# A change to a kernel

A Trainium2 kernel in raw Bass. Each change is traced through the code before it is run; then its result is given, and at the end why.

## The inputs

From the reference program:

~~~python
D_MODEL = 1024
BATCH = 1
SEQ = 256
DEPTH = 1
HEAD_DIM = 64
ROPE_DIM = HEAD_DIM // 4
ROPE_THETA = 500000.0
Q_BLOCK = 128
EPS = 1e-6
NEG_INF = -1e30
FORCED_SCORE = 1e6
NSA_HEADS = 8
NSA_KV_HEADS = 2
NSA_GROUP = NSA_HEADS // NSA_KV_HEADS
CMP_LEN = 32
CMP_STRIDE = 16
CMP_HIDDEN = 128
SLC_BLOCK = 64
SLC_TOPN = 8
WINDOW = 512
DSA_HEADS = 8
KV_LORA = 128
NOPE_DIM = HEAD_DIM - ROPE_DIM
IDX_HEADS = 8
IDX_DIM = 64
IDX_TOPK_MAX = 256
D_FF = ((8 * D_MODEL + 3 * 256 - 1) // (3 * 256)) * 256
IN_SPLITS = (NSA_HEADS * HEAD_DIM,) + (NSA_KV_HEADS * HEAD_DIM,) * 6 + (
    3 * NSA_HEADS, DSA_HEADS * HEAD_DIM, KV_LORA, ROPE_DIM, IDX_HEADS * IDX_DIM, IDX_DIM, IDX_HEADS)
IN_WIDTH = sum(IN_SPLITS)
GRID_W = 64
CTX_LEN = 256
CHUNK = 64
GLA_HEADS = 4
GLA_DK = 64
GLA_DV = 128
GLA_GATE_RANK = 16
GLA_GATE_TAU = 16.0
RET_HEADS = 4
RET_DK = 128
RET_DV = 128
RET_GAMMA_EXP0 = 5
ROPE_BASE = 10000.0
N_EXPERTS = 16
EC_CAPACITY_FACTOR = 2
EXPERT_FF = 1408
N_ADA = 6
def setup_inputs(seed=0):
    out = dict(first_inputs(seed))
    for name, value in second_inputs(seed + 1).items():
        if name != "x":
            out[name + "_2"] = value
    return out
def setup_inputs(seed=0):
    import zlib
    import numpy as np
    out = dict(_drawn_inputs(seed))
    spreads = {}
    factors = {'g_post_mix': 2.863,
     'g_post_ffn': 3.322,
     'cmp_pe': 2.953,
     'cmp_b1': 8.0,
     'cmp_b2': 8.0,
     'g_kv_norm': 3.778,
     'norm1_w_2': 5.189,
     'gla_gate_b_2': 5.672,
     'gla_norm_w_2': 8.0,
     'ret_norm_w_2': 8.0,
     'norm2_w_2': 5.898}
    for name, (base, spread) in spreads.items():
        noise = np.random.default_rng([zlib.crc32(name.encode()), seed]).standard_normal(out[name].shape)
        drawn = base * np.exp(spread * noise) if base else spread * noise
        out[name] = jnp.asarray(drawn.astype(out[name].dtype))
    for name, factor in factors.items():
        out[name] = (out[name] * factor).astype(out[name].dtype)
    return out
~~~

## The kernel

This version passes the check below. Parts that the changes do not touch are left out, as marked.

~~~python
import math
import numpy as np
import concourse.bass as bass
from concourse import mybir
from contextlib import ExitStack
F32 = mybir.dt.float32
U32 = mybir.dt.uint32
R32 = mybir.dt.float32r
ALU = mybir.AluOpType
ACT = mybir.ActivationFunctionType
AX = mybir.AxisListType
# ... lines 12 to 21 stand in the diff
Z_COLS = (1024, 1056)
# ... lines 23 to 27 left out
    for g, (_, w) in enumerate(groups):
# ... lines 29 to 32 left out
DENSE = {"in1": (G_IN1, 8), "out1": (G_OUT, 8), "gu": (G_GU, 8), "dn": (G_OUT, 22), "in2": (G_IN2, 8), "out2": (G_OUT, 8)}
PLAN = {k: dense_plan(*v) for k, v in DENSE.items()}
PLAN_CTX = dense_plan(G_CTX, 8)
def weave(done, counts, needs, main, turns):
    out = []
    while any(done[k] < counts[k] for k in main):
        for k in turns:
            if done[k] < counts[k] and all(done[a] >= n for a, n in needs.get((k, done[k]), ())):
                out.append(k)
                done[k] += 1
    return out
def schedules():
    n = {"p": 3, "f": 40, "0": 18, "1": 18, "i": 24, "d": 7, "c": 14}
    done = dict.fromkeys(n, 0)
    att = weave(done, n, {}, "p", "fp")
    needs = {}
# ... lines 49 to 54 left out
    att += "f" * (n["f"] - done["f"])
    n = {"u": 8, "n": 5}
# ... lines 57 to 67 stand in the diff
def const_table():
# ... lines 69 to 99 left out
    al, bl = a % 64, b % 64
# ... lines 101 to 110 left out
    tt = np.stack([p, p + 128], axis=1)
# ... lines 112 to 117 left out
        at, parts = 0, []
# ... lines 119 to 130 left out
PO = {}
_at = 0
for _n, _w in PCOLS:
    PO[_n] = (_at, _w)
# ... lines 135 to 149 left out
    def sig(self, name, *index):
        engine, lane, *event = name.split()
        key = f"{engine}_{lane}"
        if key not in self.sems:
            self.sems[key] = self.make(f"s_{key}")
        n = self.count[key] = self.count.get(key, 0) + 1
        if event:
            if self.dry:
                assert (name, *index) not in self.value, (name, index)
                self.value[(name, *index)] = n
            assert self.value[(name, *index)] == n, (name, index)
        self.latest[engine] = (self.sems[key], n)
        return self.sems[key], 1
    def at(self, name, *index):
        if self.dry:
            return None, 0
        engine, lane, _ = name.split()
        return self.sems[f"{engine}_{lane}"], self.value[(name, *index)]
# ... lines 168 to 172 left out
    def wait_ge(self, s, v):
        if s is not None and self.met.get(id(s), 0) < v:
            self.met[id(s)] = v
            self.e.wait_ge(s, v)
class Dry:
    def then_inc(self, s, n):
        return self
    def wait_ge(self, s, v):
        pass
# ... lines 182 to 189 left out
def build(nc, D, out, coff):
    ctx = ExitStack()
    with ctx:
# ... lines 193 to 197 left out
        sig, at, prev = book.sig, book.at, book.prev
        ncst = D["consts"].shape[1]
        CT = sb("CT", ncst)
        PT = sb("PT", NPAR)
# ... lines 202 to 207 left out
        ring = sb("ring", NRING)
        arena = sb("arena", ARENA)
        PS = ctx.enter_context(nc.psum_tensor("PS", [128, 8, 512], F32))
        PSF = PS[:, :, :].rearrange("p b n -> p (b n)")
        Xv = X[:, :].rearrange("p (t d) -> p t d", t=2)
        top = [0]
        places = {}
        def al(n):
            o = top[0]
            top[0] += n
            assert top[0] <= ARENA, (top[0], ARENA)
            v = arena[:, o:o + n]
            places[id(v)] = (v, arenaR[:, o:o + n])
            return v
        def rnd(v):
            return places[id(v)][1]
        def two(v):
            return v.rearrange("p (t d) -> p t d", t=2)
        mods2, mc2, affs2, lg = al(2048), al(64), al(48), al(8)
# ... lines 227 to 232 left out
        top[0] = at_start
        pr = al(2 * 2544)
# ... lines 235 to 237 left out
        top[0] = top_pr
        QT, DQT, IQT = al(1024), al(1024), al(1024)
# ... lines 240 to 251 left out
        top[0] = at_start
        Y1, s21, st2 = al(2048), al(8), al(4)
        Y1v = two(Y1)
        top[0] = top_pr
        HH2, gq = al(2048), al(1024)
        SG, SR = arena[:, ARENA - 2048:ARENA - 1024], arena[:, ARENA - 1024:ARENA]
        top[0] = base
        GU, th = al(22 * 256), al(512)
# ... lines 260 to 266 left out
        top[0] = base_c
        Y2, s22, GUH = al(2048), al(8), al(5632)
        Y2v = two(Y2)
        top[0] = bottom2
        hT2 = al(2048)
# ... lines 272 to 274 left out
        junk3, st3 = al(2048), al(4)
        top[0] = base2
        pj = al(2 * 3616)
        pjv = two(pj)
        pjg = al(1024)
        GW2, GBr2 = pjg[:, 0:512], pjg[:, 512:1024]
        OG, OR = pjv[:, :, 512:1024], pjv[:, :, 1568:2080]
# ... lines 282 to 295 stand in the diff
        top[0] = base2
        junkf, st4, YE, AF, s4, AT, m8, MK, RKN = al(2048), al(4), al(4096), al(32), al(8), al(256), al(8), al(32), al(32)
# ... lines 298 to 301 left out
        def C(name, lo=0, hi=None):
            late, o, w = coff[name]
            return (CT2 if late else CT)[:, o + lo:o + (w if hi is None else hi)]
        def PR(name, lo=0, hi=None):
            o, w = PO[name]
# ... lines 307 to 312 stand in the diff
        sinA = C("sinA").rearrange("p (t c) -> p t c", t=2).unsqueeze(2)
        once = {k: sem(f"s_{k}") for k in ("c1", "x", "consts", "par", "ga1m", "ga1f", "ga2m", "ga2f", "b2v", "x2", "gqm", "gqf",
                                           "ctx", "gw", "rlog", "gateb", "consts2", "gw2", "gateb2", "gnorm", "fin", "out")}
        def loaded(name):
            return once[name], 16
# ... lines 318 to 321 left out
        SRC, ORDER = {}, []
# ... lines 323 to 325 left out
        def want_ada(n):
            u = n % 24
            want("ada", n, (D["w_ada"] if n < 24 else D["w_ada_2"])[u], SLOT)
        def want_dense(S, i):
            g, k0, kk = PLAN[S][i]
            n = kk * DENSE[S][0][g][1]
            want(S, i, D["w_" + S][i][:, 0:n], n)
        n_ada = 0
        for n_ada in range(8):
# ... lines 335 to 338 left out
        n_ada = 8
# ... lines 340 to 353 left out
        for k in FFN:
# ... lines 355 to 360 left out
                want("ctx", i, D["w_ctx"][i][:, 0:n], n)
# ... lines 362 to 374 stand in the diff
        for grp in range(4):
            for x, (f0, fw) in enumerate(THIRD):
# ... lines 377 to 381 left out
        for S in PLAN:
            for i in range(len(PLAN[S])):
                HIGH[S, i] = len(HIGH)
# ... lines 385 to 395 stand in the diff
            BEFORE[k] = [holder[x] for x in range(s, s + m) if holder[x] is not None]
            for x in range(s, s + m):
                holder[x] = k
        def slot(name, i):
            s, n = PLACE[name, i]
            w = SRC[name, i][1]
            return Slot(ring[:, s * SLOT:s * SLOT + w], ringR[:, s * SLOT:s * SLOT + w], (s_ring[s], 16 * n))
        def high(S, i):
            o = (NRAW + HIGH[S, i] % NHIGH) * SLOT
# ... lines 405 to 410 stand in the diff
                return at("pe cmp mm", i)
# ... lines 412 to 416 left out
        def out_ready(S, g, t):
            last = max(i for i, x in enumerate(PLAN[S]) if x[0] == g)
# ... lines 419 to 424 stand in the diff
            cact, parts = (cact1, ada_parts) if n < 24 else (cact2, ada_parts) if n < 32 else (cact3, ada_parts3)
            return cact.rearrange("p (k m) -> p k m", k=8), parts[:, 256 * (n % 2):256 * (n % 2) + 256]
# ... lines 427 to 433 left out
        def tensor(e):
            w = Waits(e)
            mm = e.matmul
# ... lines 437 to 468 stand in the diff
                    b = banks[k // 2 % len(banks)]
                    w.wait_ge(*at(f"v {S} x0"))
                    w.wait_ge(*at(f"a {S} x1"))
                    for f in free(k):
                        w.wait_ge(*f)
                    for j in (k, k + 1):
                        for t in range(2):
                            i = tr(PS[:, b, 256 * (j % 2) + 128 * t:256 * (j % 2) + 128 * t + 128], two(junk)[:, t, 128 * j:128 * j + 128])
                    i.then_inc(*sig(f"pe {S} tr", k))
                    yield
            def dense(S, xh, xl, bank, free):
                groups, nk = DENSE[S]
                for n, (g, k0, kk) in enumerate(PLAN[S]):
                    wc = groups[g][1]
# ... lines 483 to 730 left out
                def free(g, t):
                    return [at("v nf h", 6), at("a nf h", 4)] if g < 2 else [at("v gu gn", g - 2, t)]
                d = dense("gu", tile(rnd(HH3)), tile(rnd(hT)), lambda g, t: 2 * (g % 2) + t, free)
# ... lines 734 to 740 left out
            def context():
# ... lines 742 to 776 left out
                L, KW = two(CX[:, 0:1024]), CX[:, 1024:2048].rearrange("p (d t n) -> p d t n", d=2, t=2)
# ... lines 778 to 821 left out
            lanes = {"g": ffn(), "c": context()}
            for k in FFN:
# ... lines 824 to 871 stand in the diff
# ... lines 872 to 884 left out
                for d in range(2):
                    for t in range(2):
                        w.wait_ge(*at("v gla ke", 7))
                        w.wait_ge(*at("a gla qs", 7))
                        if d:
                            w.wait_ge(*at("v gla pm", 0, t))
                        for h in range(4):
# ... lines 892 to 899 stand in the diff
                        for d in range(2):
                            w.wait_ge(*at("v gla pm", 1, 1))
                            i = mm(PS[:, 4 + t, 128 * h:128 * h + 128], PM[d][:, 512 * t + 128 * h:512 * t + 128 * h + 128],
                                   pjv[:, t, 512 + 128 * h:640 + 128 * h], start=first, stop=False, skip_group_check=True)
                            first = False
# ... lines 905 to 922 left out
                for k in range(4):
# ... lines 924 to 929 left out
                    if k % 2:
                        i.then_inc(*sig("pe gla ot", k // 2))
# ... lines 932 to 937 stand in the diff
                    for k in range(4):
# ... lines 939 to 946 stand in the diff
                            i.then_inc(*sig("pe ret tr", n, k // 2))
                yield
                for h in range(4):
# ... lines 950 to 958 left out
                    w.wait_ge(*at("v ret pr", h))
# ... lines 960 to 965 stand in the diff
                            mm(PS[:, b, 0:128], p[:, 256 * j + 128 * t:256 * j + 128 * t + 128], pjv[:, j, 2592 + 128 * h:2720 + 128 * h], start=j == 0, stop=j == 1)
                        mm(PS[:, b, 128:384], RQT[:, 256 * h + 128 * t:256 * h + 128 * t + 128], SR[:, 256 * h:256 * h + 256], start=True, stop=True).then_inc(*sig("pe ret o", h, t))
                    yield
                yield
                for k in range(4):
# ... lines 971 to 976 left out
# ... lines 977 to 988 stand in the diff
                pass
# ... lines 990 to 1082 left out
        def vector(e):
            w = Waits(e)
            tt, ts, cp = e.tensor_tensor, e.tensor_scalar, e.tensor_copy
            def stt(o, a, s, b, o0, o1):
                return e.scalar_tensor_tensor(out=o, in0=a, scalar=s, in1=b, op0=o0, op1=o1)
            def chain():
                w.wait_ge(*prev("v"))
            def silu(name, cols, cact, th):
                ov = cact.rearrange("p (k m) -> p k m", k=8)
                m = 32 // len(cols)
                for n, c in enumerate(cols):
                    t8 = th[:, 8 * n:8 * n + 8]
                    w.wait_ge(*at(f"a {name} th", n))
                    stt(t8, t8, 1.0, PR(c), ALU.add, ALU.mult).then_inc(*sig(f"v {name} th", n))
                    chain()
# ... lines 1098 to 1121 stand in the diff
                stt(dst[:, 0:8], mv[:, base_ + 8:base_ + 16, which], 1.0, g, ALU.add, ALU.mult)
                cp(dst[:, 8:16], mv[:, base_:base_ + 8, which]).then_inc(*sig(f"v {S} affine"))
            def norm(S, src, junk, st, banks, aff, dst):
# ... lines 1125 to 1138 left out
            def halves(S, j, hi, lo):
                chain()
                cp(hi, lo[0]).then_inc(*sig(f"v {S} xh", j))
                chain()
                tt(lo[1], lo[0], hi, ALU.subtract).then_inc(*sig(f"v {S} xl", j))
            def pieces(x, o):
                return x[:, o:o + 512], rnd(x)[:, o:o + 512]
            def low(S, n):
                if n < len(PLAN[S]):
                    s = slot(S, n)
                    w.wait_ge(*s.ready)
                    w.wait_ge(*at(f"a {S} hi", n))
                    tt(s.viewr, s.view, high(S, n), ALU.subtract).then_inc(*sig(f"v {S} lo", n))
            def group_end(S, n):
                g, k0, kk = PLAN[S][n]
                return g if k0 + kk == DENSE[S][1] else None
# ... lines 1155 to 1487 left out
            def log_sigmoid(S, dst, x, u):
                chain()
                stt(u, x, -1.0, x, ALU.mult, ALU.max).then_inc(*sig(f"v {S} abs"))
                w.wait_ge(*at(f"a {S} ln"))
                return stt(dst, x, 0.0, u, ALU.min, ALU.subtract)
# ... lines 1493 to 1575 left out
            for t in range(2):
                post("dn", t, Y2v, s22, mods[:, 1024:2048])
# ... lines 1578 to 1584 stand in the diff
            chain()
            for j in range(4):
                cp(rnd(HH4)[:, 512 * j:512 * j + 512], hT2[:, 512 * j:512 * j + 512]).then_inc(*sig("v in2 xh", j))
            w.wait_ge(*at("pe in2 z"))
            chain()
            for j in range(4):
# ... lines 1591 to 1603 stand in the diff
                w.wait_ge(*at("g ret gate", n))
                for t in range(2):
                    for h in range(4):
                        o = O[:, t, 128 * h:128 * h + 128]
# ... lines 1608 to 1633 stand in the diff
                    for t in range(2):
                        w.wait_ge(*at("a gla kn", n))
                        tt(KN[:, d, t, :], EK[n % 2][:, 0:256], pjv[:, t, 256:512], ALU.mult).then_inc(*sig("v gla kn", n))
# ... lines 1637 to 1690 left out
                cp(hT2[:, 0:512], PS[:, 0, :]).then_inc(*sig("v gla ot"))
                yield
            def retention():
# ... lines 1694 to 1704 stand in the diff
                        tt(tv[:, 0], x1, cb, ALU.mult)
# ... lines 1706 to 1739 left out
                for t in range(2):
# ... lines 1741 to 1744 left out
                    ts(sv[:, 0, t, :], sv[:, 0, t, :], 1.0 / 128, None, ALU.mult).then_inc(*sig("v ret"))
                    chain()
                    tt(o4, o4, sv[:, 0, t, :].unsqueeze(2).broadcast_to([128, 4, 128]), ALU.subtract).then_inc(*sig("v ret mean", t))
# ... lines 1748 to 1765 stand in the diff
                w.wait_ge(*out_ready("out2", 1, t))
# ... lines 1767 to 1841 left out
        def scalar(e):
# ... lines 1843 to 1846 left out
            def chain():
                w.wait_ge(*prev("a"))
# ... lines 1849 to 1860 stand in the diff
            def norm(S, src, junk, st, banks, aff, dst, free=()):
# ... lines 1862 to 1868 left out
                for k in range(0, 8, 2):
                    if k % 4 == 0:
# ... lines 1871 to 1874 left out
                        else:
                            for j in (k, k + 1):
                                i = act(dst[:, 256 * j:256 * j + 256], PS[:, b, 256 * (j % 2):256 * (j % 2) + 256], ACT.Identity,
                                        scale=aff[:, j:j + 1], bias=aff[:, 8 + j:9 + j])
                            i.then_inc(*sig(f"a {S} h", k))
                    yield
            def top_half(S, n):
                if n < len(PLAN[S]):
                    s = slot(S, n)
                    w.wait_ge(*s.ready)
                    if high_before[S, n] is not None:
                        w.wait_ge(*used(*high_before[S, n]))
                    act(high(S, n), s.view, ACT.Copy).then_inc(*sig(f"a {S} hi", n))
            def group_end(S, n):
                g, k0, kk = PLAN[S][n]
                return g if k0 + kk == DENSE[S][1] else None
# ... lines 1891 to 2061 left out
            def log_sigmoid(S, u):
                w.wait_ge(*at(f"v {S} abs"))
                act(u, u, ACT.Exp, scale=-1.0).then_inc(*sig(f"a {S} exp"))
                chain()
                act(u, u, ACT.Ln, bias=1.0).then_inc(*sig(f"a {S} ln"))
            def context():
# ... lines 2068 to 2093 left out
                KW = CX[:, 1024:2048].rearrange("p (d t n) -> p d t n", d=2, t=2)
# ... lines 2095 to 2112 left out
            lanes = {"g": ffn(), "c": context()}
# ... lines 2114 to 2127 left out
            w.wait_ge(*at("v ctx pre", 1))
# ... lines 2129 to 2149 stand in the diff
                    w.wait_ge(*ready[t])
                    for h in range(4):
                        chain()
# ... lines 2153 to 2165 stand in the diff
                for d in range(2):
# ... lines 2167 to 2187 left out
                yield
# ... lines 2189 to 2199 stand in the diff
                for h in range(4):
                    act(DM[:, 512 * h:512 * h + 512], C("Rm"), ACT.Exp, scale=lg[:, 4 + h:5 + h])
                    act(TH[:, 512 * h:512 * h + 512], C("Rp"), ACT.Exp, scale=lg[:, h:h + 1]).then_inc(*sig("a ret dm", h))
                yield
                yield
# ... lines 2205 to 2212 stand in the diff
                        w.wait_ge(*at("v ret ga"))
                        act(GAr, GAr, ACT.Exp).then_inc(*sig("a ret ga"))
                    yield
                    yield
                    yield
# ... lines 2218 to 2231 stand in the diff
            for t in range(2):
# ... lines 2233 to 2260 left out
        def gpsimd(e):
            w = Waits(e)
            def chain():
                w.wait_ge(*prev("g"))
# ... lines 2265 to 2289 left out
            for h in range(4):
                dm, t_ = DM[:, 512 * h:512 * h + 512], TH[:, 512 * h:512 * h + 512]
                w.wait_ge(*at("a ret dm", h))
                e.tensor_tensor(dm, dm, t_, ALU.mult).then_inc(*sig("g ret"))
# ... lines 2294 to 2299 stand in the diff
                    th_, gg = TH[:, 512 * (2 * n + t):512 * (2 * n + t) + 512], pjv[:, t, c0:c0 + 512]
                    w.wait_ge(*at("a ret th", n, t))
                    e.tensor_scalar(th_, th_, 0.5, 0.5, ALU.mult, ALU.add).then_inc(*sig("g ret"))
                    chain()
                    e.tensor_tensor(gg, gg, th_, ALU.mult).then_inc(*sig("g ret"))
# ... lines 2305 to 2314 stand in the diff
            w.wait_ge(*at("a nr sq", 1))
# ... lines 2316 to 2319 left out
        def sync(e):
            w = Waits(e)
            for k in ORDER:
                s, _ = PLACE[k]
# ... lines 2324 to 2354 left out
        c0, n = groups[g]
# ... lines 2356 to 2361 left out
    I = {k: np.asarray(v) for k, v in I.items()}
# ... lines 2363 to 2374 left out
    gate, up = I["w_gate_up"][0][:, 0:2816], I["w_gate_up"][0][:, 2816:]
    gu = [x[:, f:f + 256] for f in range(0, 2816, 256) for x in (gate, up)]
# ... lines 2377 to 2436 left out
~~~

## The check

Each version is built for the chip and then run in the instruction-level simulator with its race detector on. The run must end, and the outputs must be finite and agree with the reference within bounds. A version can fail by a data race, a semaphore race, a deadlock, NaN or inf, wrong values, a read of memory that it has not written, or a refusal by the build. The simulator fills memory that was never written with NaN and refuses most reads of bytes that still belong to an earlier tile.

## Change 1, to the kernel above

~~~diff
--- before.py
+++ after.py
@@ -12,10 +12,11 @@
 SLOT = 2048
 NRAW = 9
 NHIGH = 3
+KEPT = 4
 EPS = 1e-6
 NEG = -1e30
 G_IN1 = [(0, 512), (512, 512), (1024, 512), (1536, 512), (2048, 496)]
-G_IN2 = [(0, 512), (512, 512), (1056, 512), (1568, 512), (2080, 512), (2592, 512), (3104, 512)]
+G_IN2 = [(0, 512), (1568, 512), (2080, 512), (512, 512), (2592, 512), (3104, 512), (1056, 512)]
 G_CTX = [(256, 256), (512, 512), (2080, 512), (2592, 512)]
 G_GU = [(512 * g, 512) for g in range(11)]
 G_OUT = [(0, 512), (512, 512)]
@@ -57,11 +58,10 @@
     nf = list("un") + ["u"] * 7 + ["n"] * 4
     n = {"g": 23, "c": 22}
     ffn = weave(dict.fromkeys(n, 0), n, {}, "gc", "gc")
-    n2 = list("un") + ["u"] * 9 + ["n"] * 4
-    n = {"f": 22, "g": 17, "r": 17}
-    done = dict.fromkeys(n, 0)
-    gla = weave(done, n, {}, "gr", "fgr")
-    gla += "f" * (n["f"] - done["f"])
+    n2 = list("uuunuuuunnnn") + ["u"] * 10
+    n = {"w": 14, "g": 16, "r": 17, "t": 2}
+    needs = {("g", 1): [("w", 3)], ("g", 10): [("w", 9)], ("r", 0): [("w", 6)], ("r", 5): [("w", 11)], ("t", 0): [("w", 12)], ("t", 1): [("w", 14)]}
+    gla = weave(dict.fromkeys(n, 0), n, needs, "wgrt", "wgrt")
     return att, nf, ffn, n2, gla
 ATT, NF, FFN, N2, GLA = schedules()
 LATE = ("Mf", "Mb", "mskf", "mskb", "Rp", "Rm", "cosR", "sinR", "H4")
@@ -282,14 +282,16 @@
         after_pj = top[0]
         HH4 = al(2048)
         top[0] = after_pj
-        RQT, RKT = al(1024), al(1024)
+        top[0] = after_pj + 2048
         SGN = [al(32), al(32)]
         KEf = al(2048)
         Lf, QEf, QS, GAr = al(1024), al(1024), al(64), al(16)
         GZx = al(256)
         assert top[0] <= ARENA - 2048
-        scr = ring[:, NRAW * SLOT:(NRAW + NHIGH) * SLOT]
-        TH, DM, tmpG, gn = scr[:, 0:2048], scr[:, 2048:4096], scr[:, 4096:5120], scr[:, 5120:6144]
+        scr = ring[:, KEPT * SLOT:NRAW * SLOT]
+        TH, DM, RQT, RKT = scr[:, 0:2048], scr[:, 2048:4096], scr[:, 4096:5120], scr[:, 5120:6144]
+        gqT, gkT, PM1, tmpG = scr[:, 6144:6656], scr[:, 6656:7168], scr[:, 7168:8192], scr[:, 8192:9216]
+        EK = [scr[:, 9216:9728], scr[:, 9728:10240]]
         top[0] = after_pj + 2048
         Y3, HH5, HH6 = al(2048), al(1024), al(1024)
         Y3v = two(Y3)
@@ -307,6 +309,7 @@
             return PT[:, o + lo:o + (w if hi is None else hi)]
         ada_parts3, cact3, th3 = PR("wuk"), PR("wuv", 0, 256), PR("wuv", 256, 272)
         GWc, GBrc = PR("wuk"), PR("wuv")
+        gn = PT[:, PO["wuk"][0]:PO["wuk"][0] + 1024]
         GZW = PR("wz").rearrange("p (k n) -> p k n", k=8)
         ident = C("ident")
         cosA = C("cosA").rearrange("p (t c) -> p t c", t=2).unsqueeze(2)
@@ -362,13 +365,13 @@
             seen[k] += 1
         for i in range(len(PLAN["dn"])):
             want_dense("dn", i)
-        for j in range(5):
+        for j in range(16):
             want_ada(n_ada + j)
-        n_ada += 5
-        for i in range(len(PLAN["in2"])):
+            if j in (2, 4):
+                want_dense("in2", j // 2 - 1)
+        first_in2 = len(ORDER)
+        for i in range(2, len(PLAN["in2"])):
             want_dense("in2", i)
-        for j in range(11):
-            want_ada(n_ada + j)
         for i in range(len(PLAN["out2"])):
             want_dense("out2", i)
         first_moe = len(ORDER)
@@ -385,11 +388,18 @@
         high_before = {}
         for (S, i), j in HIGH.items():
             high_before[S, i] = next((k for k, v in HIGH.items() if v == j - NHIGH), None)
+        turn = {k: n + (20 if k in (("in2", 0), ("in2", 1)) else 0) for n, k in enumerate(ORDER)}
         PLACE, BEFORE, uses, holder = {}, {}, [0] * (NRAW + NHIGH), [None] * (NRAW + NHIGH)
         for k, j in HIGH.items():
             holder[NRAW + j % NHIGH] = k
         for n, k in enumerate(ORDER):
-            s = n % NRAW if n < first_moe else 2 * ((n - first_moe + (first_moe % NRAW + 1) // 2) % ((NRAW + NHIGH) // 2))
+            if n == first_moe:
+                for x in range(KEPT, NRAW):
+                    holder[x] = ("mixer", None)
+            if n < first_moe:
+                s = min(range(NRAW if n < first_in2 else KEPT), key=lambda x: -1 if holder[x] is None else turn[holder[x]])
+            else:
+                s = (4, 6, 2, 0, 8, 10)[(n - first_moe) % 6]
             m = 1 if n < first_moe else 2
             uses[s] += 1
             PLACE[k] = (s, uses[s])
@@ -405,6 +415,8 @@
             g, k0, kk = PLAN[S][i]
             return ringR[:, o:o + kk * DENSE[S][0][g][1]]
         def used(name, i):
+            if name == "mixer":
+                return at("pe ret ot", 1)
             if name == "ada":
                 return at("pe ada mm", i)
             if name == "w1c":
@@ -419,6 +431,8 @@
             return at(f"pe {S} slot", last) if t else at(f"pe {S} t0", g)
         def tile(x):
             return lambda k, t: x[:, 256 * k + 128 * t:256 * k + 128 * t + 128]
+        def ada_bank(n):
+            return 6 if n > 31 and n % 2 == 0 else 7
         def ada_names(n):
             return ("ada1", "ba1", mc, mods) if n < 24 else ("ada2" if n < 32 else "ada3", "ba2", mc2, mods2)
         def ada_bufs(n):
@@ -437,32 +451,43 @@
             def tr(o, i):
                 k = i.shape[0]
                 return e.transpose(o, i, ident[0:k, 0:k])
-            def ada(n):
+            def ada_mm(n):
                 name = ada_names(n)[0]
-                cact, part = ada_bufs(n)
-                s = slot("ada", n)
+                cact, _ = ada_bufs(n)
+                s, b = slot("ada", n), ada_bank(n)
                 wv = s.view.rearrange("p (k n) -> p k n", k=8)
                 w.wait_ge(*s.ready)
                 w.wait_ge(*at(f"v {name} cact"))
                 if n:
-                    w.wait_ge(*at("v ada out", n - 1))
+                    w.wait_ge(*at("v ada out", n - 1 if n < 33 else n - 2))
                 for k in range(8):
                     j = k % 4
-                    i = mm(PS[32 * j:32 * j + 32, 7, 0:256], cact[:, k, :], wv[:, k, :], start=k < 4, stop=k >= 4, tile_position=(0, 32 * j))
+                    i = mm(PS[32 * j:32 * j + 32, b, 0:256], cact[:, k, :], wv[:, k, :], start=k < 4, stop=k >= 4, tile_position=(0, 32 * j))
                 i.then_inc(*sig("pe ada mm", n))
-                yield
+            def ada_out(n):
+                _, part = ada_bufs(n)
+                b = ada_bank(n)
                 w.wait_ge(*loaded("consts"))
                 w.wait_ge(*at("a ada acc", n))
                 if ada_row(n) is not None:
-                    i = mm(PS[:, 7, 256:512], C("selb"), part, start=True, stop=True)
+                    i = mm(PS[:, b, 256:512], C("selb"), part, start=True, stop=True)
                 else:
                     for c in range(2):
-                        i = mm(PS[:, 7, 256 + 2 * c:258 + 2 * c], part[:, 128 * c:128 * c + 128], C("selc"), start=True, stop=True)
+                        i = mm(PS[:, b, 256 + 2 * c:258 + 2 * c], part[:, 128 * c:128 * c + 128], C("selc"), start=True, stop=True)
                 i.then_inc(*sig("pe ada out", n))
-                yield
             def adas(first, last):
                 for n in range(first, last):
-                    yield from ada(n)
+                    ada_mm(n)
+                    yield
+                    ada_out(n)
+                    yield
+            def adas_ahead(first, last):
+                for n in range(first, last + 1):
+                    if n < last:
+                        ada_mm(n)
+                    if n > first:
+                        ada_out(n - 1)
+                    yield
             def norm(S, junk, banks, free):
                 yield
                 for k in range(0, 8, 2):
@@ -824,48 +849,49 @@
                 next(lanes[k])
             for _ in dense("dn", tile(rnd(GUH)), tile(rnd(GU)), lambda g, t: 2 * t + g, lambda g, t: [at("v gu gn", 10, 0), at("v gu gn", 10, 1)]):
                 pass
-            lanes = {"u": adas(32, 37), "n": norm("n2", junk3, (4, 5, 6), lambda k: [at("a gu gt", 10), at("a ctx sr", 3), at("v ctx sr", 2)] if k < 6 else [at("a n2 h", 0)])}
+            lanes = {"u": adas_ahead(32, 48), "n": norm("n2", junk3, (4, 5), lambda k: [at("a gu gt", 10), at("a ctx sr", 3), at("v ctx sr", 2)] if k < 4 else [at("a n2 h", 0) if k == 4 else at("v n2 h", 2)])}
             for k in N2:
                 next(lanes[k])
             w.wait_ge(*at("v n2 h", 6))
             w.wait_ge(*at("a n2 h", 4))
+            w.wait_ge(*at("v ada out", 46))
             for k in range(8):
                 i = mm(PS[0:32, 6, 0:256], GZW[:, k, :], hT2[:, 256 * k:256 * k + 256], start=k == 0, stop=k == 7)
             i.then_inc(*sig("pe in2 z"))
-            for _ in dense("in2", tile(rnd(HH4)), tile(rnd(hT2)), lambda g, t: 2 * (g % 2) + t,
-                           lambda g, t: [at("v dn y", 0), at("v dn y", 1)] if g < 2 else [at("v in2 ev" if t else "a in2 ev", g - 2)]):
-                pass
+            def w_in2():
+                def free(g, t):
+                    if g:
+                        return [at("v in2 ev" if t else "a in2 ev", g - 1)]
+                    return [at("v ada out", 47) if t else at("v dn y", 1)]
+                yield from dense("in2", tile(rnd(HH4)), tile(rnd(hT2)), lambda g, t: 7 if t else 2, free)
             def gla():
-                gqT, gkT = hT2[:, 0:512], hT2[:, 512:1024]
+                w.wait_ge(*loaded("gw2"))
+                w.wait_ge(*at("v in2 z"))
+                w.wait_ge(*at("v dn y", 1))
+                for t in range(2):
+                    mm(PS[:, t, :], GZx[0:32, 128 * t:128 * t + 128], GW2[0:32, :], start=True, stop=True).then_inc(*sig("pe gla pre", t))
+                yield
                 w.wait_ge(*loaded("consts2"))
                 w.wait_ge(*at("a in2 ev", 0))
                 w.wait_ge(*at("v in2 ev", 0))
-                w.wait_ge(*at("a in2 ev", 6))
-                w.wait_ge(*at("v in2 ev", 6))
+                w.wait_ge(*at("v gla pre", 1))
                 for n, c0 in enumerate((0, 256)):
                     for k in range(2):
                         for t in range(2):
                             i = tr(PS[:, n, 256 * k + 128 * t:256 * k + 128 * t + 128], pjv[:, t, c0 + 128 * k:c0 + 128 * k + 128])
                     i.then_inc(*sig("pe gla qk", n))
                 yield
-                yield
-                w.wait_ge(*loaded("gw2"))
-                w.wait_ge(*at("v in2 z"))
-                for t in range(2):
-                    w.wait_ge(*at("v gla gq"))
-                    w.wait_ge(*at("a gla gk"))
-                    mm(PS[:, t, :], GZx[0:32, 128 * t:128 * t + 128], GW2[0:32, :], start=True, stop=True).then_inc(*sig("pe gla pre", t))
-                yield
                 L = two(Lf)
                 KN = pjv[:, :, 0:512].rearrange("p t (d n) -> p d t n", d=2)
                 KE = KEf.rearrange("p (d h t) -> p d h t", d=2, h=4)
                 QE = QEf.rearrange("p (d c t) -> p d c t", d=2, c=2)
-                PM = [Lf, hT2[:, 0:1024]]
+                PM = [Lf, PM1]
                 n = 0
                 for d in range(2):
                     M = C("Mf") if d == 0 else C("Mb")
                     for t in range(2):
                         w.wait_ge(*at("v gla L"))
+                        w.wait_ge(*(at("a gla gk") if n else at("v gla gq")))
                         if n > 1:
                             w.wait_ge(*at("a gla kn", n - 2))
                         mm(PS[:, n % 2, 0:256], M, L[:, t, 256 * d:256 * d + 256], start=True, stop=True).then_inc(*sig("pe gla kn", n))
@@ -892,8 +918,8 @@
                             i = mm(PS[:, t, 128 * h:128 * h + 128], KE[:, d, h, 128 * t:128 * t + 128], QE[:, d, h // 2, 128 * t:128 * t + 128], start=True, stop=True)
                         i.then_inc(*sig("pe gla sc", d, t))
                     yield
-                w.wait_ge(*at("v n2 h", 6))
-                w.wait_ge(*at("a n2 h", 4))
+                w.wait_ge(*at("a in2 ev", 3))
+                w.wait_ge(*at("v in2 ev", 3))
                 for t in range(2):
                     first = True
                     for h in range(4):
@@ -932,6 +958,8 @@
                 yield
             def retention():
                 yield
+                w.wait_ge(*at("v dn y", 1))
+                w.wait_ge(*at("v in2 z"))
                 yield
                 for n, c0 in enumerate((1568, 2080)):
                     w.wait_ge(*at("v ret ro", 1, 1))
@@ -939,8 +967,6 @@
                         b = 3 if k < 2 else 6
                         if n and k % 2 == 0:
                             w.wait_ge(*(at("v ret tr", 0) if k == 0 else at("a ret tr", 0)))
-                        elif k % 2 == 0:
-                            w.wait_ge(*(at("v in2 z") if k else at("v in2 ev", 5)))
                         for t in range(2):
                             i = tr(PS[:, b, 256 * (k % 2) + 128 * t:256 * (k % 2) + 128 * t + 128], pjv[:, t, c0 + 128 * k:c0 + 128 * k + 128])
                         if k % 2:
@@ -960,6 +986,8 @@
                     p = pjv[:, h % 2, 2080:2592]
                     for t in range(2):
                         b = 6 if t else 3
+                        w.wait_ge(*at("a in2 ev", 4))
+                        w.wait_ge(*at("v in2 ev", 4))
                         if h and t:
                             w.wait_ge(*at("v ret o", h - 1, 1))
                         for j in range(2):
@@ -977,12 +1005,14 @@
                     if k % 2:
                         i.then_inc(*sig("pe ret ot", k // 2))
                 yield
-            lanes = {"f": adas(37, 48), "g": gla(), "r": retention()}
+            def gate_tanh():
+                yield
+                yield
+            lanes = {"w": w_in2(), "g": gla(), "r": retention(), "t": gate_tanh()}
             for k in GLA:
                 next(lanes[k])
             hh2 = [tile(rnd(HH5)), tile(rnd(HH6))]
-            ll2 = [tile(rnd(hT2)), tile(rnd(RKT))]
-            for _ in dense("out2", lambda k, t: hh2[k // 4](k % 4, t), lambda k, t: ll2[k // 4](k % 4, t), lambda g, t: 2 * t + g,
+            for _ in dense("out2", lambda k, t: hh2[k // 4](k % 4, t), tile(rnd(hT2)), lambda g, t: 2 * t + g,
                            lambda g, t: [at("v gla ot"), at("a gla ot"), at("v ret ot"), at("a ret ot")]):
                 pass
             for _ in norm("nr", junkf, (4, 5, 6, 7), lambda k: [at("v ada out", 47)]):
@@ -1098,24 +1128,32 @@
                     i = ts(ov[:, :, n * m:n * m + m], t8.unsqueeze(2).broadcast_to([128, 8, m]), 0.5, None, ALU.mult)
                     i.then_inc(*sig(*((f"v {name} cact",) if n == len(cols) - 1 else (f"v {name} part", n))))
             def ada(n):
+                yield
+                ada_out(n)
+                yield
+            def ada_out(n):
                 _, bias, mcol, mrow = ada_names(n)
-                yield
+                b = ada_bank(n)
                 w.wait_ge(*at("pe ada out", n))
                 r = ada_row(n)
                 if r is not None:
                     w.wait_ge(*loaded(("ga1m", "ga1f") [r.start // 1024] if n < 24 else ("ga2m", "ga2f")[r.start // 1024]))
-                    i = tt(mrow[:, r], PS[:, 7, 256:512], mrow[:, r], ALU.add)
+                    i = tt(mrow[:, r], PS[:, b, 256:512], mrow[:, r], ALU.add)
                 else:
                     w.wait_ge(*loaded("c1" if n < 24 else "par"))
                     for z in range(2):
                         c = 2 * (n % 24) + z
                         m = 2 * (c if c < 16 else c - 8)
-                        i = ts(mcol[:, m:m + 2], PS[:, 7, 256 + 2 * z:258 + 2 * z], PR(bias, c, c + 1), None, ALU.add)
+                        i = ts(mcol[:, m:m + 2], PS[:, b, 256 + 2 * z:258 + 2 * z], PR(bias, c, c + 1), None, ALU.add)
                 i.then_inc(*sig("v ada out", n))
-                yield
             def adas(first, last):
                 for n in range(first, last):
                     yield from ada(n)
+            def adas_ahead(first, last):
+                for n in range(first, last + 1):
+                    if n > first:
+                        ada_out(n - 1)
+                    yield
             def affine(S, mcol, base_, which, g, dst):
                 mv = mcol.rearrange("p (n c) -> p n c", c=2)
                 chain()
@@ -1578,7 +1616,7 @@
             silu("ada3", ("c2", "cx"), cact3, th3)
             low("in2", 0)
             low("in2", 1)
-            lanes = {"u": adas(32, 37), "n": norm("n2", Xv, junk3, st3, (4, 5, 6), affs2[:, 0:16], hT2)}
+            lanes = {"u": adas_ahead(32, 48), "n": norm("n2", Xv, junk3, st3, (4, 5), affs2[:, 0:16], hT2)}
             for k in N2:
                 next(lanes[k])
             w.wait_ge(*at("a n2 h", 4))
@@ -1591,13 +1629,18 @@
                 c = slice(512 * j, 512 * j + 512)
                 tt(rnd(hT2)[:, c], hT2[:, c], rnd(HH4)[:, c], ALU.subtract).then_inc(*sig("v in2 xl", j))
             cp(GZx[0:32, :], PS[0:32, 6, 0:256]).then_inc(*sig("v in2 z"))
-            for n in range(len(PLAN["in2"])):
-                low("in2", n + 2)
-                g = group_end("in2", n)
-                if g is not None:
-                    c0, wc = G_IN2[g]
-                    w.wait_ge(*out_ready("in2", g, 1))
-                    cp(pjv[:, 1, c0:c0 + wc], PS[:, 2 * (g % 2) + 1, 0:wc]).then_inc(*sig("v in2 ev", g))
+            def w_in2():
+                for n in range(len(PLAN["in2"])):
+                    low("in2", n + 2)
+                    g = group_end("in2", n)
+                    if g is not None:
+                        c0, wc = G_IN2[g]
+                        w.wait_ge(*out_ready("in2", g, 1))
+                        cp(pjv[:, 1, c0:c0 + wc], PS[:, 7, 0:wc]).then_inc(*sig("v in2 ev", g))
+                    if n == 13:
+                        low("out2", 0)
+                        low("out2", 1)
+                    yield
             def head_norm(S, n, O, c0):
                 sv = SGN[n].rearrange("p (a t h) -> p a t h", a=4, t=2)
                 w.wait_ge(*at(f"g {S} rs"))
@@ -1608,26 +1651,23 @@
                         i = stt(o, o, sv[:, 2, t, h:h + 1], pjv[:, t, c0 + 128 * h:c0 + 128 * h + 128], ALU.mult, ALU.mult)
                 i.then_inc(*sig(f"v {S} hn"))
             def gla():
-                gqT, gkT = hT2[:, 0:512], hT2[:, 512:1024]
-                EK = [hT2[:, 1024:1536], hT2[:, 1536:2048]]
+                L = two(Lf)
+                w.wait_ge(*loaded("gateb2"))
+                for t in range(2):
+                    w.wait_ge(*at("pe gla pre", t))
+                    tt(L[:, t, :], PS[:, t, :], GBr2, ALU.add).then_inc(*sig("v gla pre", t))
+                log_sigmoid("glag", Lf, Lf, QEf).then_inc(*sig("v gla"))
+                chain()
+                ts(Lf, Lf, 1.0 / 16.0, None, ALU.mult).then_inc(*sig("v gla L"))
+                yield
                 w.wait_ge(*loaded("consts2"))
                 w.wait_ge(*at("pe gla qk", 0))
                 cp(gqT, PS[:, 0, :]).then_inc(*sig("v gla gq"))
                 yield
-                yield
-                L = two(Lf)
-                w.wait_ge(*loaded("gateb2"))
-                for t in range(2):
-                    w.wait_ge(*at("pe gla pre", t))
-                    tt(L[:, t, :], PS[:, t, :], GBr2, ALU.add).then_inc(*sig("v gla pre", t))
-                log_sigmoid("glag", Lf, Lf, QEf).then_inc(*sig("v gla"))
-                chain()
-                ts(Lf, Lf, 1.0 / 16.0, None, ALU.mult).then_inc(*sig("v gla L"))
-                yield
                 KE = KEf.rearrange("p (d h t) -> p d h t", d=2, h=4)
                 QE = QEf.rearrange("p (d c t) -> p d c t", d=2, c=2)
                 KN = pjv[:, :, 0:512].rearrange("p t (d n) -> p d t n", d=2)
-                PM = [Lf, hT2[:, 0:1024]]
+                PM = [Lf, PM1]
                 QSv = QS.rearrange("p (d c n) -> p d c n", d=2, c=2)[:, :, :, 0:8]
                 n = 0
                 for d in range(2):
@@ -1694,11 +1734,11 @@
                 cosR = C("cosR").rearrange("p (t c) -> p t c", t=2)
                 sinR = C("sinR").rearrange("p (t c) -> p t c", t=2)
                 w.wait_ge(*loaded("consts2"))
-                w.wait_ge(*at("a in2 ev", 6))
-                for t in range(2):
-                    for n, (c0, tmp) in enumerate(((1568, RKT), (2080, tmpG))):
+                w.wait_ge(*at("a in2 ev", 2))
+                for t in range(2):
+                    for n, c0 in enumerate((1568, 2080)):
                         x = pjv[:, t, c0:c0 + 512].rearrange("p (h d) -> p h d", h=4)
-                        tv = tmp.rearrange("p (f h c) -> p f h c", f=4, h=4)
+                        tv = tmpG.rearrange("p (f h c) -> p f h c", f=4, h=4)
                         cb, sbn = (v[:, t].unsqueeze(1).broadcast_to([128, 4, 64]) for v in (cosR, sinR))
                         x1, x2 = x[:, :, 0:64], x[:, :, 64:128]
                         chain()
@@ -1748,18 +1788,18 @@
                 yield
                 head_norm("ret", 1, OR, 3104)
                 w.wait_ge(*at("pe ret ot", 0))
-                cp(RKT[:, 0:512], PS[:, 3, :]).then_inc(*sig("v ret ot"))
-                yield
-            lanes = {"f": adas(37, 48), "g": gla(), "r": retention()}
+                cp(hT2[:, 1024:1536], PS[:, 3, :]).then_inc(*sig("v ret ot"))
+                yield
+            def gate_tanh():
+                yield
+                yield
+            lanes = {"w": w_in2(), "g": gla(), "r": retention(), "t": gate_tanh()}
             for k in GLA:
                 next(lanes[k])
             affine("nr", mc2, 16, 0, PR("n2"), affs2[:, 16:32])
-            low("out2", 0)
-            low("out2", 1)
             for j in range(4):
                 w.wait_ge(*at("a gla ot" if j < 2 else "a ret ot"))
-                x = pieces(hT2, 512 * j) if j < 2 else pieces(RKT, 512 * j - 1024)
-                halves("out2", j, rnd(HH5 if j < 2 else HH6)[:, 512 * (j % 2):512 * (j % 2) + 512], x)
+                halves("out2", j, rnd(HH5 if j < 2 else HH6)[:, 512 * (j % 2):512 * (j % 2) + 512], pieces(hT2, 512 * j))
             for n in range(4):
                 low("out2", n + 2)
             for t in range(2):
@@ -1849,12 +1889,19 @@
             def silu(name, cols, th):
                 for n, c in enumerate(cols):
                     act(th[:, 8 * n:8 * n + 8], PR(c), ACT.Tanh, scale=0.5).then_inc(*sig(f"a {name} th", n))
-            def ada(n):
+            def ada_acc(n):
                 _, part = ada_bufs(n)
                 w.wait_ge(*at("pe ada mm", n))
-                act(part, PS[:, 7, 0:256], ACT.Copy).then_inc(*sig("a ada acc", n))
-                yield
-                yield
+                act(part, PS[:, ada_bank(n), 0:256], ACT.Copy).then_inc(*sig("a ada acc", n))
+            def ada(n):
+                ada_acc(n)
+                yield
+                yield
+            def adas_ahead(first, last):
+                for n in range(first, last + 1):
+                    if n < last:
+                        ada_acc(n)
+                    yield
             def adas(first, last):
                 for n in range(first, last):
                     yield from ada(n)
@@ -2129,21 +2176,26 @@
             silu("ada3", ("c2", "cx"), th3)
             top_half("in2", 0)
             top_half("in2", 1)
-            lanes = {"u": adas(32, 37), "n": norm("n2", Xv, junk3, st3, (4, 5, 6), affs2[:, 0:16], hT2, [at("v dn x", 0), at("v dn x", 1)])}
+            lanes = {"u": adas_ahead(32, 48), "n": norm("n2", Xv, junk3, st3, (4, 5), affs2[:, 0:16], hT2, [at("v dn x", 0), at("v dn x", 1)])}
             for k in N2:
                 next(lanes[k])
             w.wait_ge(*at("pe n2 tr", 6))
             load("gw2", GW2[0:32, :], D["gate_w"])
             load("gateb2", GBr2, row("gateb"))
-            for n in range(len(PLAN["in2"])):
-                top_half("in2", n + 2)
-                g = group_end("in2", n)
-                if g is not None:
-                    c0, wc = G_IN2[g]
-                    w.wait_ge(*out_ready("in2", g, 0))
-                    act(pjv[:, 0, c0:c0 + wc], PS[:, 2 * (g % 2), 0:wc], ACT.Copy).then_inc(*sig("a in2 ev", g))
-            w.wait_ge(*at("pe in2 slot", len(PLAN["in2"]) - 1))
+            w.wait_ge(*at("pe ada out", 47))
             load("gnorm", gn, row("gnorm"))
+            def w_in2():
+                for n in range(len(PLAN["in2"])):
+                    top_half("in2", n + 2)
+                    g = group_end("in2", n)
+                    if g is not None:
+                        c0, wc = G_IN2[g]
+                        w.wait_ge(*out_ready("in2", g, 0))
+                        act(pjv[:, 0, c0:c0 + wc], PS[:, 2, 0:wc], ACT.Copy).then_inc(*sig("a in2 ev", g))
+                    if n == 13:
+                        top_half("out2", 0)
+                        top_half("out2", 1)
+                    yield
             def squares(S, n, O, T1, ready):
                 sv = SGN[n].rearrange("p (a t h) -> p a t h", a=4, t=2)
                 for t in range(2):
@@ -2153,13 +2205,10 @@
                         i = act(T1[:, 0:128], O[:, t, 128 * h:128 * h + 128], ACT.Square, accum_out=sv[:, 1, t, h:h + 1])
                         i.then_inc(*sig(*((f"a {S} sq",) if t and h == 3 else (f"a {S}",))))
             def gla():
-                gkT = hT2[:, 512:1024]
-                EK = [hT2[:, 1024:1536], hT2[:, 1536:2048]]
+                log_sigmoid("glag", QEf)
+                yield
                 w.wait_ge(*at("pe gla qk", 1))
                 act(gkT, PS[:, 1, :], ACT.Copy).then_inc(*sig("a gla gk"))
-                yield
-                yield
-                log_sigmoid("glag", QEf)
                 yield
                 QSv = QS.rearrange("p (d c n) -> p d c n", d=2, c=2)[:, :, :, 0:8]
                 n = 0
@@ -2189,11 +2238,13 @@
                 w.wait_ge(*at("pe gla ot", 1))
                 act(hT2[:, 512:1024], PS[:, 1, :], ACT.Copy).then_inc(*sig("a gla ot"))
                 yield
-            def gate_tanh(n, c0):
-                for t in range(2):
-                    w.wait_ge(*at("g ret dm", 2 * n + t))
-                    w.wait_ge(*at("v in2 ev", 6))
-                    act(TH[:, 512 * (2 * n + t):512 * (2 * n + t) + 512], pjv[:, t, c0:c0 + 512], ACT.Tanh, scale=0.5).then_inc(*sig("a ret th", n, t))
+            def gate_tanh():
+                for n, c0, g in ((1, 3104, 5), (0, 1056, 6)):
+                    for t in range(2):
+                        w.wait_ge(*at("g ret dm", 2 * n + t))
+                        w.wait_ge(*at("v in2 ev" if t else "a in2 ev", g))
+                        act(TH[:, 512 * (2 * n + t):512 * (2 * n + t) + 512], pjv[:, t, c0:c0 + 512], ACT.Tanh, scale=0.5).then_inc(*sig("a ret th", n, t))
+                    yield
             def retention():
                 w.wait_ge(*loaded("consts2"))
                 w.wait_ge(*at("v ctx lg"))
@@ -2205,8 +2256,6 @@
                 for n in range(2):
                     w.wait_ge(*at("pe ret tr", n, 1))
                     act((RQT, RKT)[n][:, 512:1024], PS[:, 6, :], ACT.Copy).then_inc(*sig("a ret tr", n))
-                gate_tanh(1, 3104)
-                gate_tanh(0, 1056)
                 yield
                 for h in range(4):
                     if h == 0:
@@ -2218,14 +2267,12 @@
                 squares("ret", 1, OR, RQT[:, 0:128], [at("v ret mean", 0), at("v ret mean", 1)])
                 yield
                 w.wait_ge(*at("pe ret ot", 1))
-                act(RKT[:, 512:1024], PS[:, 6, :], ACT.Copy).then_inc(*sig("a ret ot"))
-                yield
-            lanes = {"f": adas(37, 48), "g": gla(), "r": retention()}
+                act(hT2[:, 1536:2048], PS[:, 6, :], ACT.Copy).then_inc(*sig("a ret ot"))
+                yield
+            lanes = {"w": w_in2(), "g": gla(), "r": retention(), "t": gate_tanh()}
             for k in GLA:
                 next(lanes[k])
-            w.wait_ge(*at("v ret pr", 3))
-            w.wait_ge(*at("g ret gate", 0))
-            for n in range(6):
+            for n in range(2, 4):
                 top_half("out2", n)
             for _ in norm("nr", Xv, junkf, st4, (4, 5, 6, 7), affs2[:, 16:32], hT2, [at("v out2 x", 0), at("v out2 x", 1)]):
                 pass
@@ -2294,6 +2341,10 @@
                 chain()
                 e.tensor_tensor(dm[:, 0:128], dm[:, 0:128], ident, ALU.add)
                 e.tensor_tensor(dm[:, 384:512], dm[:, 384:512], ident, ALU.add).then_inc(*sig("g ret dm", h))
+            w.wait_ge(*at("pe gla qe", 7))
+            w.wait_ge(*at("v gla ke", 7))
+            e.memset(Lf, 0.0)
+            e.memset(PM1, 0.0).then_inc(*sig("g gla pm"))
             w.wait_ge(*loaded("gnorm"))
             for n, c0 in ((1, 3104), (0, 1056)):
                 for t in range(2):
@@ -2305,10 +2356,6 @@
                     chain()
                     i = e.tensor_tensor(gg, gg, gn[:, 512 * n:512 * n + 512], ALU.mult)
                     i.then_inc(*sig(*(("g ret gate", n) if t else ("g ret",))))
-            w.wait_ge(*at("pe gla qe", 7))
-            w.wait_ge(*at("v gla ke", 7))
-            e.memset(Lf, 0.0)
-            e.memset(hT2[:, 0:1024], 0.0).then_inc(*sig("g gla pm"))
             for S, n in (("gla", 0), ("ret", 1)):
                 w.wait_ge(*at(f"a {S} sq"))
                 rstd(S, dst=SGN[n][:, 16:24], ms=SGN[n][:, 8:16], d=128)
~~~

### Trace

1. Hunks in order.
- KEPT=4; G_IN2 reordered to 0, 1568, 2080, 512, 2592, 3104, 1056.
- N2 and GLA re-woven: "w" carries in2, "t" the gate tanh; lane "f" is gone.
- RQT/RKT leave the arena. `scr` becomes ring slots 4..8 and also holds gqT, gkT, PM1, tmpG and EK. gn moves to PT at wuk.
- ORDER: ada 32..47 now precede most of in2. PLACE picks slots by `turn`; the MoE slots change; a "mixer" holder is added.
- ada is split into mm/acc/out, with bank 6 for even n above 31. The n2 norm loses bank 6.
- PE, vector and scalar: in2 becomes a lane on banks 2 and 7; gla computes pre before qk; ret ot lands in hT2.
- gpsimd: the memsets move ahead of the gates and target PM1.

2. Space in `scr`. Slots 4..8 give 5*2048 = 10240 floats. TH 0-2048, DM to 4096, RQT to 5120, RKT to 6144, gqT to 6656, gkT to 7168, PM1 to 8192, tmpG to 9216, EK to 10240. It fits exactly. In the arena, `top[0] = after_pj + 2048` replaces RQT+RKT (2048), so SGN, KEf and Lf keep their addresses and HH4, now live during gla, is no longer overlaid.

3. Generator counts. N2 has 3+4+10 = 17 "u" and 5 "n". `range(32, 49)` yields 17 times on all three engines, and the PE norm yields 1+4 times. gla drops one yield on each engine, 17 to 16. in2 has 7 groups of two pieces (8*512 over slots of 2048), so 14 "w". The body of `dense` is left out; one yield per piece is taken from its use, not seen.

4. The weave by hand. Rounds 1-2: w, g0 then w alone. Round 3: w3, g1. Round 6: w6, g5th step, r0. Round 9: w9. Round 10: g index 8, r index 4. Round 11: w11 releases r index 5. Round 12: w12, t0. Round 14: w14, t1. The gla tail (index 15) falls in round 17 and the retention tail in round 22. PE, vector and scalar share this order, so among them each step leans on earlier or same-round work.

5. ada pipeline, banks 6 and 7. Does anything overwrite a bank early? ada_mm(32) is on bank 6 and waits for v ada out 31. ada_mm(33) on bank 7 waits for out 31, and bank 7's last ada user is 31; the context lane's later uses of bank 7 fall under the cact wait of step 6. ada_mm(34) on bank 6 waits for out 32; 47 waits for 45. `part` alternates by n%2, and its previous reader, PE out n-2, precedes v ada out n-2. Scalar's acc and vector's out of neighbouring n sit in different banks, which matters because the Trainium skill says two engines in one bank and quadrant collide.

6. Bank 6 before ada_mm(32): the old norm waited there on `at("a ctx sr", 3), at("v ctx sr", 2)`. The new PE line waits on `at(f"v {name} cact")`. Vector issues that cact after its context lane, and it follows `a ada3 th`, which scalar issues after its own context lane. The Trainium skill gives both queues as strict FIFO, and the cact path has chain waits in between. This holds, less directly than before.

7. n2 norm on banks 4 and 5: k=4 reuses bank 4 and waits a n2 h 0; k=6 reuses bank 5 and waits v n2 h 2. Scalar owns k%4==0, vector the other k. The names match. in2 z on bank 6 waits `v ada out 46`, the last even n.

8. in2 banks. t0 is on 2, t1 on 7. First trip: bank 2 waits v dn y 1 (dn bank 2t+g with t=1, g=0), bank 7 waits ada out 47. Later trips wait ev g-1 of the evacuating engine. Do gla or retention use 2 or 7? The printed ones use 0, 1, 4, 5, 3 and 6. The score lines of retention are left out; the absence of a wait for t=0 in `if h and t` suits scores on bank 3. Not settled by print, but nothing shown conflicts.

9. Ring order. Let ada32 be position 0. in2 0 sits at 3 (turn 23), in2 1 at 6 (turn 26), ada37..47 at 7..17, and in2 2 at 18 = first_in2. Positions 0-8 evict dn. Positions 9-17 evict ada 32..40 (turns 0,1,2,4,5,7,8,9,10), never in2 0 or 1. From 18 on only slots 0..3 serve. Should both pinned pieces lie there, two slots rotate: in2 4 replaces in2 2 after the PE used it. The PE needs only low(2), issued at trip 0, and ev 0, issued at trip 1. No cycle.

10. Can scratch in slots 4..8 be written while the PE still reads in2 0 or 1, or an ada? Scalar waits `pe ada out 47` first. The DM/TH exps come at r0, after a in2 ev 2, whose group 2 matmuls follow group 0 on the PE; the Trainium skill says matmuls complete in program order. gqT and gkT are copied after pe gla qk, issued behind pieces 0..2. EK is written after pe gla kn, issued behind pieces 0..3. tmpG comes after a in2 ev 2; PM1 comes later still.

11. End of scratch: MoE loads wait on `at("pe ret ot", 1)`. TH's last reader is the gpsimd gate 0, ahead of the gla head norm and gla ot, which the PE issues before ret ot. RQT's junk writes precede a ret sq, g rs and ret hn. Slot pairs (4,6,2,0,8,10) cover all twelve, and slots 9-11 keep their HIGH holders.

12. hT2 is now in2's low operand throughout. Its next writers are gla ot and ret ot copies, which wait on PE transposes in rounds 17 and 22, behind w14. out2 reads `tile(rnd(hT2))` over all 2048 columns, and halves fills j=0..3 after a gla ot and a ret ot.

13. gla data. pre goes to banks 0 and 1 after v dn y 1; qk waits v gla pre 1; kn n=0 (bank 0) waits gq, n=1 (bank 1) waits gk, n>1 waits kn n-2. The value matmuls read 512..1023, group 3, under `at("a in2 ev", 3)` and `at("v in2 ev", 3)`. Retention reads groups 1 and 2 behind ev 2 and chain, and group 4 with both ev 4 waits. The tanh reads group 5 at 3104 and group 6 at 1056, matching the new list.

14. gn. PT from wuk, 1024 floats, loaded after pe ada out 47: parts and cact3 are dead. Whether wuk plus wuv spans 1024 rests on PCOLS, left out; if wz fell inside, GZW would be damaged while in2 z reads it. No printed line shows that.

15. gpsimd order. The memset needs gla qe 7 and ke 7 after the ret dm loop (scalar r0, round 6); the gates need t0 and t1. No earlier gla step needs a gate before the head norm. PM1 zeroes 1024 floats, the size vector and PE use. out2 high 3 waits out2 0's use, which needs only finished copies.

16. Weighing. No printed line gives an unordered access, a cycle or a missing write. The riskiest new access is scratch in slots 4..8 over in2 0 and 1, closed by `w.wait_ge(*out_ready("in2", g, 0))` at group 2 and matmul order. The remaining doubt is unseen: the banks of left-out gla and retention lines, and the width of wuk. The forecast is a pass, with a race as the likeliest alternative.

Verdict before the run: it passes the check (chance of passing: 72 in 100).

### Result

The version passed the check. It also gave the right result on a Trainium2 chip.

## Why change 1 passed

A near version failed with a data race:

~~~text
RaceCondition: Single-core race (core 0)
READ(arena) without proper synchronization with prior op WRITE(arena) which is Activation instruction #351, but this READ is only synchronized with Activation instructions through #350.
Prior Instruction I-1373 : ACT Activation wait:S[s_pe_in2]>=18 out=[dt.float32@arena_set+9116:[[23161, 128], [1, 512]]] in=[dt.float32@PS_set+1024:[[4096, 128], [1, 512]], 0, 1, 0] func=ActivationFunctionType.Copy  update:S[s_a_in2]++1
[cut]
~~~

From that version to this one:

~~~diff
--- before.py
+++ after.py
@@ -2243,5 +2243,5 @@
                     for t in range(2):
                         w.wait_ge(*at("g ret dm", 2 * n + t))
-                        w.wait_ge(*at("v in2 ev", g))
+                        w.wait_ge(*at("v in2 ev" if t else "a in2 ev", g))
                         act(TH[:, 512 * (2 * n + t):512 * (2 * n + t) + 512], pjv[:, t, c0:c0 + 512], ACT.Tanh, scale=0.5).then_inc(*sig("a ret th", n, t))
                     yield
~~~

The riskiest place is the new scalar `gate_tanh`. It reads `pjv[:, t, c0:c0 + 512]` soon after `w_in2` has filled it: t0 comes in round 12, the round of the piece that ends group 5, and t1 in round 14, the round of the piece that ends group 6. For `t=0` the writer is scalar itself, through `act(pjv[:, 0, c0:c0 + wc], PS[:, 2, 0:wc], ACT.Copy)`; for `t=1` it is vector.

The near version waited on `v in2 ev` for both halves. That orders the vector copy only, and the waits behind it reach scalar's copies just through the group before. The message fits this: the prior write is Activation #351, a Copy from PSUM offset 1024 (1024/512 = bank 2) that increments `s_a_in2`, and the read is synchronized only through #350. The read's own instruction is cut, but the only line that differs is the wait before the tanh, and it differs only for `t=0`.

The deciding rule follows from the message and the repair together: issue order on scalar does not order its read after its own write; a wait or an explicit drain is needed. The skill page on the vector engine agrees and reports a stale ScalarE accumulator. `"v in2 ev" if t else "a in2 ev"` supplies that wait.

In the old kernel scalar first waited `pe ret tr`, behind `v ret ro` and vector's wait on `a in2 ev` 6.

The trace in hindsight. Steps 8, 10 and 13 carried the forecast by ordering the in2 banks, the ring scratch and most column groups. The risk that the near run exposes was not closed, though: step 13 says only "The tanh reads group 5 at 3104 and group 6 at 1056", which is true, and never quotes the wait for the `t=0` half that scalar writes itself.

Step 3 took one yield per piece of `dense` from its use; step 6 leans on context lines left out; step 8 guessed the score bank; step 14 left the width of `wuk` open. The pass means the simulator met no failure from these; it does not print the lines.

To carry over. When a re-weave brings a read close behind its writer and drops the cross-engine round trip between them, check each half of the buffer against the engine that writes it, including a half that the reading engine writes itself.
